# A change to a kernel

A Trainium2 kernel in raw Bass. Each change is traced through the code before it is run; then its result is given, and at the end why.

## The inputs

From the reference program:

~~~python
D_MODEL = 1024
BATCH = 1
SEQ = 256
DEPTH = 2
CHUNK = 64
N_MEM = 256
NORM_EPS = 1e-6
NEG_BIG = -1e30
GATE_CLIP = 60.0
MIX_WIDTH = D_MODEL
POOL_WIDTH = MIX_WIDTH // 2
POOL_WINDOWS = (2, 4, 8, 16)
POOL_GROUPS = len(POOL_WINDOWS)
POOL_GROUP_DIM = POOL_WIDTH // POOL_GROUPS
REC_WIDTH = MIX_WIDTH - POOL_WIDTH
REC_EXPAND = 128
REC_HEADS = REC_WIDTH // REC_EXPAND
REC_HEAD_DIM = REC_WIDTH // REC_HEADS
ATT_HEADS = 16
ATT_HEAD_DIM = MIX_WIDTH // ATT_HEADS
BAND_CHUNKS = 8
BAND = (BAND_CHUNKS + 1) * CHUNK
REL_CLIP = 256
MEM_HEADS = 4
MEM_HEAD_DIM = D_MODEL // MEM_HEADS
FF_DIM = 4 * D_MODEL
N_EVEN = (DEPTH + 1) // 2
N_ODD = DEPTH // 2
N_A_LAYERS = DEPTH // 2
N_B_LAYERS = DEPTH - N_A_LAYERS
HEAD_DIM = 64
SB_HEADS = D_MODEL // HEAD_DIM
SWA_Q_HEADS = D_MODEL // HEAD_DIM
SWA_KV_HEADS = 4
SWA_GROUP = SWA_Q_HEADS // SWA_KV_HEADS
WINDOW = 128
Q_BLOCK = 128
D_FF = 2816
ROPE_THETA = 10000.0
RMS_EPS = 1e-6
FFN_RES_SCALE = 0.5
def setup_inputs(seed=0):
    out = dict(first_inputs(seed))
    for name, value in second_inputs(seed + 1).items():
        if name != "x":
            out[name + "_2"] = value
    return out
def setup_inputs(seed=0):
    import zlib
    import numpy as np
    out = dict(_drawn_inputs(seed))
    spreads = {}
    factors = {'rec_out_gain': 2.774,
     'rel_bias': 4.163,
     'ffn1_norm_2': 8.0,
     'mix_norm_2': 8.0,
     'ffn2_norm_2': 8.0,
     'kv_norm_2': 8.0,
     'swa_sinks_2': 200.0,
     'final_norm_2': 23.749}
    for name, (base, spread) in spreads.items():
        noise = np.random.default_rng([zlib.crc32(name.encode()), seed]).standard_normal(out[name].shape)
        drawn = base * np.exp(spread * noise) if base else spread * noise
        out[name] = __import__('jax').numpy.asarray(drawn.astype(out[name].dtype))
    for name, factor in factors.items():
        out[name] = (out[name] * factor).astype(out[name].dtype)
    return out
~~~

## The kernel

This version passes the check below. Parts that the changes do not touch are left out, as marked.

~~~python
from contextlib import ExitStack
import numpy as np
import concourse.bass as bass
from concourse import mybir
P = 128
S = 256
TB = S // P
D = 1024
KT = D // P
CH = 256
RAW = 3
RING = 3
AHEAD = RING - 1
# ... lines 14 to 17 left out
FF = 4096
DFF = 2816
LEVELS = (64, 32, 16, 8, 4, 2, 1)
POOL_WINDOWS = (2, 4, 8, 16)
GATE_CLIP = 60.0
N_NORMS = 24
WARM_START, WARM_POST, WARM_ADD, WARM_BLOCK = 20, 21, 8, 3
PAIRS = 8
PARTS = ("v0", "q0", "k0", "q1", "k1", "q2", "k2", "v1", "q3", "k3", "v2", "v3")
SCORES_BEHIND = {3: 0, 4: 1, 5: 2, 6: 3, 7: 4, 8: 5, 10: 6, 11: 7}
# ... lines 28 to 37 stand in the diff
    t["ident"] = np.eye(P)
    t["after"] = (i[:, None] > i[None, :])
    t["upto"] = (i[:, None] <= i[None, :])
    span, pair = [], []
    for m in LEVELS:
        half = (i // m) % 2
# ... lines 44 to 48 left out
        same = (i[:, None] // (2 * m)) == (i[None, :] // (2 * m))
        pair.append(same & (half[:, None] == 0) & (half[None, :] == 1))
    t["span"] = np.concatenate(span, 1)
    t["pair"] = np.concatenate(pair, 1)
# ... lines 53 to 87 left out
def build(nc, a, out):
# ... lines 89 to 94 left out
    X = mybir.AxisListType.X
    ctx = ExitStack()
    def sb(name, shape, dt=f32):
        return ctx.enter_context(nc.sbuf_tensor(name, shape, dt))
    def sem(name):
        return ctx.enter_context(nc.semaphore(name))
    with ctx:
        raw = sb("raw", [P, RAW, 2048])
        w_hi = sb("w_hi", [P, RING, 2048], f32r)
# ... lines 104 to 113 stand in the diff
        ident = sb("ident", [P, P])
        zeros = sb("zeros", [P, 512], bf16)
        stat = sb("stat", [P, 8, 2 * N_NORMS])
        eps = sb("eps", [P, 3])
        ident_b = sb("ident_b", [P, P], bf16)
        unseen_b = sb("unseen_b", [P, P], bf16)
        arena = sb("arena", [P, 15872])
        Y = ctx.enter_context(nc.psum_tensor("Y", [P, 4, 512], f32))
        C = ctx.enter_context(nc.psum_tensor("C", [P, 4, 512], f32))
        used = [0]
        def room(cols, start=None):
            at = used[0] if start is None else start
# ... lines 126 to 128 left out
        def tiles(ap, n):
            return ap.rearrange("p (a b) -> p a b", a=n)
# ... lines 131 to 134 left out
        both = [tiles(room(4 * S), 4) for _ in range(2)]
# ... lines 136 to 157 left out
        SEEN = 3 * P
        front = room(2 * SEEN + 4 * S)
        pr_all = room(3 * 2 * SEEN)
        pT_all = room(3 * 2 * S)
        bias = [front[:, 2 * SEEN + i * 2 * S:2 * SEEN + (i + 1) * 2 * S] for i in range(2)]
        sc = [front[:, i * SEEN:(i + 1) * SEEN] for i in range(2)]
        pr = [pr_all[:, i * 2 * S:(i + 1) * 2 * S] for i in range(3)]
        pT = [pT_all[:, i * 2 * S:(i + 1) * 2 * S] for i in range(3)]
# ... lines 166 to 172 left out
        rot = [room(2 * S) for _ in range(2)]
        kdup = tiles(room(4 * S), 4)
        mem_kT = tiles(room(8 * S, rope_at), 8)
        pair_pr = [tiles(pr_all[:, i * 2 * SEEN:(i + 1) * 2 * SEEN], 2) for i in range(3)]
        head_pT = [pT_all[:, i * SEEN:(i + 1) * SEEN] for i in range(4)]
        band_sc = sc + [room(SEEN) for _ in range(2)]
# ... lines 179 to 184 stand in the diff
        chunk_done = sem("chunk_done")
        cols_copied = sem("cols_copied")
        up_used = sem("up_used")
        y_ready = sem("y_ready")
        squared = sem("squared")
        guessed = sem("guessed")
        x_ready = sem("x_ready")
        xn_ready = sem("xn_ready")
        xt_ready = sem("xt_ready")
        at_hi = sem("at_hi")
# ... lines 195 to 200 stand in the diff
        act_seq = sem("act_seq")
        dve_seq = sem("dve_seq")
        tokens_in = [sem(f"tokens_in{b}") for b in range(TB)]
        mem_in, ident_in = sem("mem_in"), sem("ident_in")
        setup = sem("setup")
        out_done = sem("out_done")
# ... lines 207 to 233 left out
        turned, rotated = sem("turned"), sem("rotated")
# ... lines 235 to 290 left out
        for l in range(2):
# ... lines 292 to 298 left out
            if l == 0:
                net += [("norm", "at"), ("kv_cols", kv_cols, kv_to), ("norm", "same")]
        net += [("norm", "out")]
        N_REL, N_GLU = FF // CH, DFF // CH
        def counts(s):
            if s[0] == "norm":
                return dict(norm=1, rms=s[1] != "same", xn=2, turned=4 * (s[1] != "out"))
            if s[0] == "post":
                return dict(norm=1, rms=1, x=2)
            if s[0] == "meanwhile":
                return dict(norm=2, rms=2, x=2, xn=2, turned=4, chunk=len(s[1]), copied=len(s[1]))
            if s[0] == "add":
                return dict(x=2)
            if s[0] == "cols":
                return dict(chunk=len(s[1]), copied=len(s[1]))
            if s[0] == "even_cols":
                return dict(norm=1, rms=1, xn=2, turned=4, chunk=len(s[1]), copied=len(s[1]))
# ... lines 316 to 324 stand in the diff
                return dict(head=2 * PAIRS, ctx=PAIRS)
            if s[0] == "att":
                return dict(chunk=16, copied=12, y=1, ctx=PAIRS, head=2 * PAIRS * (s[1] == "band"))
            if s[0] == "kv_cols":
                return dict(chunk=len(s[1]), copied=len(s[1]), rot=1)
            if s[0] == "q_cols":
# ... lines 331 to 337 stand in the diff
                so_far[k] += v
        N_CHUNKS = so_far["chunk"]
        REL_TURNS, GLU_TURNS = (N_REL - 2) // 3, (N_GLU - 2) // 2
        gain_done = []
        for s, at in before:
            if s[0] in ("post", "meanwhile"):
                gain_done.append((x_ready, at.x + TB))
            if s[0] in ("norm", "even_cols", "meanwhile"):
# ... lines 346 to 352 stand in the diff
        def stick_bank(h):
# ... lines 354 to 359 stand in the diff
        def att_pair(k, i):
            return hid_pairs[k][:, i, :] if i < 6 else (at_h, at_l)[k][:, i, :]
        def part_bank(i):
            return Y[:, i % 2, :]
        def att_bank(p):
            return Y[:, 2 + p % 2, 0:S] if p < 5 else C[:, (p - 5) % 2, 0:S]
# ... lines 366 to 369 left out
        block = ctx.enter_context(nc.Block())
        @block.sync
        def _(sp):
# ... lines 373 to 380 left out
            for s, at in before:
# ... lines 382 to 395 left out
                elif s[0] == "relu_ff":
                    l, end = s[1], n + 2 * N_REL - 1
                    load(col("w_ff1", l, 0), n % RAW, n)
                    with nc.sync.Fori(0, (N_REL - 1) // 3) as t:
                        for j in range(3):
                            up, down = n + 1 + 2 * j, n + 2 + 2 * j
# ... lines 402 to 404 left out
                elif s[0] == "swiglu":
# ... lines 406 to 408 left out
                    with nc.sync.Fori(0, (N_GLU - 1) // 2) as t:
                        for j in range(2):
                            gate = n + 2 + 3 * j
# ... lines 412 to 415 left out
                elif s == ("norm", "out"):
                    for b in range(TB):
                        sp.wait_ge(xn_ready, at.xn + b + 1)
                        sp.dma_start(out[0, b * P:(b + 1) * P, :], xn[:, b, :]).then_inc(out_done, 16)
            sp.wait_ge(out_done, 16 * TB)
        @block.gpsimd
        def _(pool):
# ... lines 423 to 433 left out
            for s, at in before:
# ... lines 435 to 439 left out
                if s[0] == "even_cols":
                    pool.dma_start(lb, a["rec_lb_logits"][0].partition_broadcast(P)).then_inc(lb_in, 16)
                    pool.wait_ge(chunk_done, at.chunk + 2)
                    for i in range(2):
                        pool.dma_start(pool_c[i], a["pool"][:, i * 4 * S:(i + 1) * 4 * S]).then_inc(pool_in, 16)
                    pool.wait_ge(chunk_done, at.chunk + 4)
# ... lines 446 to 459 left out
                elif s[0] == "att" and s[1] == "band":
# ... lines 461 to 464 left out
                    def load_bias(p):
                        if p >= 2:
                            pool.wait_ge(scores_scaled, at.head + 2 * p - 2)
# ... lines 468 to 491 left out
        def _(act):
# ... lines 493 to 499 left out
            def hi(n, t=None):
                if n >= N_CHUNKS:
                    return
                step = (lambda k, v: v) if t is None else (lambda k, v: t * k + v)
                act.wait_ge(loaded[n % RAW], step(6 // RAW * 16, 16 * (n // RAW + 1)))
                if n >= RING:
                    act.wait_ge(chunk_done, step(6, n - RING + 1))
                nc.scalar.activation(w_hi[:, n % RING, :], raw[:, n % RAW, :], ACT.Copy).then_inc(hi_split, 1)
            def guess(src, b, at):
                j = 2 * at.rms + b
                nc.scalar.activation(xn[:, b, :], src, ACT.Square, accum_out=stat[:, 0, j:j + 1]).then_inc(squared, 1)
# ... lines 511 to 526 left out
            def norm_hi(to, at, banks, blocks=range(TB)):
                for b in blocks:
                    for h in range(2):
                        act.wait_ge(xt_ready, at.turned + 2 * b + h + 1)
                        nc.scalar.activation((mem_h if to == "mem" else at_h)[:, 4 * h:4 * h + 4, b * P:(b + 1) * P],
                                             tiles(banks[:, 2 * b + h, :], 4), ACT.Copy).then_inc(at_hi, 1)
# ... lines 533 to 553 left out
            def post(at, behind_rows):
                for b in range(TB):
                    if b == 0:
                        act.wait_ge(y_ready, at.y)
                    else:
                        if behind_rows:
                            hi(at.chunk - 1 + AHEAD)
                        act.wait_ge(chunk_done, at.chunk)
                    guess(Y[:, 2 * b:2 * b + 2, :], b, at)
            def copied(i, specs, to, at):
                act.wait_ge(chunk_done, at.chunk + i + 1)
                f = ACT.Silu if specs is even_cols and i < 2 else ACT.Copy
                nc.scalar.activation(to[i], tiles(C[:, i % 4, :], 2), f).then_inc(cols_copied, 1)
            def part_copied(i, kind, at):
                act.wait_ge(chunk_done, at.chunk + i + 1)
# ... lines 569 to 571 left out
                nc.scalar.activation(to, src, ACT.Copy, scale=size).then_inc(cols_copied, 1)
            def meanwhile(specs, to, at, behind_rows):
# ... lines 574 to 576 left out
                for i in range(n):
# ... lines 578 to 580 left out
                    copied(i, specs, to, at)
# ... lines 582 to 585 left out
            def cols(specs, to, at):
                for i in range(len(specs)):
                    hi(at.chunk + i + AHEAD)
                    copied(i, specs, to, at)
            def kv_cols_(to, at):
                for i in range(2):
                    hi(at.chunk + i + AHEAD)
                    if i == 1:
                        norm_hi("mem", at, C)
                    act.wait_ge(chunk_done, at.chunk + i + 1)
                    nc.scalar.activation(to[i], tiles(Y[:, 2 + i, :], 2), ACT.Copy).then_inc(cols_copied, 1)
            def rows(at, first):
                for i in range(first, 3):
# ... lines 599 to 611 stand in the diff
                hi(n + AHEAD)
                act.wait_ge(chunk_done, n + 1)
                nc.scalar.activation(relu[0], front_bank(same), ACT.Relu).then_inc(cols_copied, 1)
                act.wait_ge(cols_copied, at.copied + 1)
                nc.scalar.activation(full[0], relu[0], ACT.Square).then_inc(front_ready, 1)
                hi(n + 1 + AHEAD)
                front_out(at).then_inc(hid_hi, 1)
                units(1)
                hi(n + 2 + AHEAD)
                def two(j, t=None):
                    hi(n + 1 + 2 * j + AHEAD, t)
                    units(j + 1, t)
                    hi(n + 2 + 2 * j + AHEAD, t)
                with nc.scalar.Fori(0, REL_TURNS) as t:
                    for j in range(1, 4):
                        two(j, t)
                for j in range(1 + 3 * REL_TURNS, N_REL - 1):
                    two(j)
                hi(n + 2 * N_REL - 1 + AHEAD)
            def swiglu(at):
# ... lines 632 to 639 stand in the diff
                hi(n + 1 + AHEAD)
                def three(j, t=None):
                    b = n + 2 + 3 * j + AHEAD
                    hi(b, t)
                    gate(j + 1, t)
                    if j == 0:
# ... lines 646 to 649 left out
                with nc.scalar.Fori(0, GLU_TURNS) as t:
                    for j in range(1, 3):
                        three(j, t)
                for j in range(1 + 2 * GLU_TURNS, N_GLU - 1):
                    three(j)
                hi(n + 3 * N_GLU - 1 + AHEAD)
            def contexts(i, at, kind):
                if kind == "stick":
                    act.wait_ge(weights_used, 2 * i + 2)
                else:
                    act.wait_ge(probs_used, at.head + (i + 1 if kind == "mem" else 2 * i + 2))
                if kind == "mem":
                    nc.scalar.activation(at_h[:, 2 * i:2 * i + 2, :], tiles(ctx_bank(kind, i), 2), ACT.Copy).then_inc(ctx_hi, 1)
                elif kind == "band":
                    nc.scalar.activation(tiles(att_pair(0, i), 2), backwards(att_bank(i)), ACT.Copy).then_inc(ctx_hi, 1)
                elif kind == "stick":
                    nc.scalar.activation(att_pair(0, i), att_bank(i), ACT.Copy).then_inc(ctx_hi, 1)
                else:
                    nc.scalar.activation(at_h[:, i, :], ctx_bank(kind, i), ACT.Copy).then_inc(ctx_hi, 1)
            def softmax(heads, at):
                h0 = at.head
                for i in range(heads + 4):
# ... lines 672 to 680 left out
                    if 2 <= i < heads + 2:
# ... lines 682 to 685 left out
                        nc.scalar.activation(pT[k % 2], C[:, 2 + k % 2, :], ACT.Copy).then_inc(probs_copied, 1)
# ... lines 687 to 735 left out
            def even_cols_(specs, to, at):
                f = f_t.rearrange(flat)
                for i in range(len(specs)):
# ... lines 739 to 760 left out
                    elif i == 8:
                        act.wait_ge(lb_scaled, 1)
                        nc.scalar.activation(xn[:, 0, :], xn[:, 0, :], ACT.Ln, bias=1.0).then_inc(gates_ln, 1)
# ... lines 764 to 767 left out
            def even(at):
# ... lines 769 to 787 left out
                for b in range(TB):
                    act.wait_ge(rec_turned, b + 1)
                    nc.scalar.activation(at_h[:, 4:8, b * P:(b + 1) * P], tiles(C[:, b, :], 4), ACT.Copy).then_inc(rec_hi, 1)
# ... lines 791 to 827 left out
        def _(dve):
# ... lines 829 to 834 left out
            def lo(n, t=None):
                if n >= N_CHUNKS:
                    return
                dve.wait_ge(hi_split, n + 1 if t is None else t * 6 + (n + 1))
                V.tensor_tensor(w_lo[:, n % RING, :], raw[:, n % RAW, :], w_hi[:, n % RING, :].bitcast(f32),
                                ALU.subtract).then_inc(lo_split, 1)
# ... lines 841 to 845 left out
            def rms(b, at):
                j = 2 * at.rms + b
                guess, v4, part, r = (stat[:, k, j:j + 1] for k in (2, 3, 4, 6))
# ... lines 849 to 862 left out
            def norm_scale(to, at, blocks=range(TB)):
                for b in blocks:
                    src = mem_x[:, b, :] if to == "mem" else x[:, b, :]
                    scaled(src, b, at, to == "same").then_inc(xn_ready, 1)
            def norm_lo(to, at, banks, blocks=range(TB)):
                h, l = (mem_h, mem_l) if to == "mem" else (at_h, at_l)
                for b in blocks:
                    for k in range(2):
                        dve.wait_ge(at_hi, at.turned + 2 * b + k + 1)
                        part = (slice(None), slice(4 * k, 4 * k + 4), slice(b * P, (b + 1) * P))
                        V.tensor_tensor(l[part], tiles(banks[:, 2 * b + k, :], 4), h[part].bitcast(f32),
                                        ALU.subtract).then_inc(at_lo, 1)
# ... lines 875 to 889 left out
            def post_add(b):
                V.tensor_tensor(x[:, b, :], x[:, b, :], xn[:, b, :], ALU.add).then_inc(x_ready, 1)
# ... lines 892 to 927 left out
            def add(factor, at, blocks=range(TB)):
                for b in blocks:
                    if b == 0:
                        dve.wait_ge(y_ready, at.y)
                    else:
                        dve.wait_ge(chunk_done, at.chunk)
                    V.scalar_tensor_tensor(x[:, b, :], Y[:, 2 * b:2 * b + 2, :].rearrange(flat), factor, x[:, b, :],
                                           ALU.mult, ALU.add).then_inc(x_ready, 1)
            def cols(first, n, at):
                for i in range(first, n):
# ... lines 938 to 947 stand in the diff
                lo(n + AHEAD)
                front_out(at, hid_hi, at.hid_hi + 1)
                lo(n + 1 + AHEAD)
                units(1)
                lo(n + 2 + AHEAD)
                def two(j, t=None):
                    lo(n + 1 + 2 * j + AHEAD, t)
                    units(j + 1, t)
                    lo(n + 2 + 2 * j + AHEAD, t)
                with nc.vector.Fori(0, REL_TURNS) as t:
                    for j in range(1, 4):
                        two(j, t)
                for j in range(1 + 3 * REL_TURNS, N_REL - 1):
                    two(j)
            def swiglu(at):
                n = at.chunk
# ... lines 964 to 971 stand in the diff
                    V.tensor_tensor(hid_l[:, j % 2, :], full[j % 2], hid_h[:, j % 2, :].bitcast(f32),
                                    ALU.subtract).then_inc(hid_lo, 1)
                lo(n + AHEAD)
                lo(n + 1 + AHEAD)
# ... lines 976 to 984 stand in the diff
                    units(j + 1, t)
                    lo(b + 2, t)
                three(0)
                with nc.vector.Fori(0, GLU_TURNS) as t:
                    for j in range(1, 3):
                        three(j, t)
                for j in range(1 + 2 * GLU_TURNS, N_GLU - 1):
                    three(j)
            def contexts(i, at, kind):
                dve.wait_ge(ctx_hi, at.ctx + i + 1)
                if kind == "mem":
                    V.tensor_tensor(at_l[:, 2 * i:2 * i + 2, :], tiles(ctx_bank(kind, i), 2),
                                    at_h[:, 2 * i:2 * i + 2, :].bitcast(f32), ALU.subtract).then_inc(ctx_lo, 1)
                elif kind == "band":
                    V.tensor_tensor(tiles(att_pair(1, i), 2), backwards(att_bank(i)), tiles(att_pair(0, i).bitcast(f32), 2),
                                    ALU.subtract).then_inc(ctx_lo, 1)
                elif kind == "stick":
                    V.tensor_tensor(att_pair(1, i), att_bank(i), att_pair(0, i).bitcast(f32), ALU.subtract).then_inc(ctx_lo, 1)
                else:
                    V.tensor_tensor(at_l[:, i, :], ctx_bank(kind, i), at_h[:, i, :].bitcast(f32),
                                    ALU.subtract).then_inc(ctx_lo, 1)
            def softmax(heads, at):
                h0 = at.head
                for i in range(heads + 5):
                    if i < heads:
                        two = slice(2 * i, 2 * i + 2)
# ... lines 1011 to 1013 left out
                        V.reduce_max(a_stat[:, 4, two], tiles(C[:, i % 2, :], 2), X).then_inc(scores_scaled, 1)
# ... lines 1015 to 1054 left out
            def shares(kind, p, at):
                four = slice(4 * p, 4 * p + 4)
                dve.wait_ge(probs_ready, at.head + 2 * p + 2)
# ... lines 1058 to 1060 left out
            def probs_out(p, at):
                for h in (2 * p, 2 * p + 1):
                    dve.wait_ge(probs_turned, at.head + h + 1)
                    if h >= 4:
                        dve.wait_ge(probs_used, at.head + h - 3)
# ... lines 1066 to 1108 left out
            def rope_(t, c, done, bank=None):
                turned_to = Y[:, c if bank is None else bank, :]
                cos, sin = (rope[:, i:i + 1, :].broadcast_to([P, 2, S]) for i in range(2))
                dve.wait_ge(turned, done + c + 1)
# ... lines 1113 to 1116 left out
                V.tensor_tensor(halves(t, c), tiles(rot[0], 2), tiles(rot[1], 2), ALU.add).then_inc(rotated, 1)
# ... lines 1118 to 1133 left out
            def even_cols_(n, at):
                f = f_t.rearrange(flat)
                by_block = lambda t: t[:, None, :].broadcast_to([P, TB, 512])
                for i in range(n):
                    lo(at.chunk + i + AHEAD)
                    if i == 0:
                        dve.wait_ge(lb_in, 16)
                        V.tensor_tensor(lb, lb, lb, ALU.subtract).then_inc(lb_shifted, 1)
# ... lines 1142 to 1146 left out
                    elif i == 3:
                        dve.wait_ge(cols_copied, at.copied + 4)
# ... lines 1149 to 1159 left out
                    elif i == 6:
                        dve.wait_ge(gates_exp, 1)
                        again(V.scalar_tensor_tensor(soft_f, f, 0.0, soft_f, ALU.min, ALU.subtract))
                        V.tensor_tensor(key, soft_f, f, ALU.subtract).then_inc(keys_shared, 1)
                    elif i == 7:
                        V.tensor_tensor(tiles(xn[:, 0, :], 2), tiles(exp_f, 2), by_block(lb), ALU.mult).then_inc(lb_scaled, 1)
                        dve.wait_ge(keys_exp, 1)
                        V.tensor_tensor(tiles(key, 2), tiles(key, 2), by_block(not_lb), ALU.mult).then_inc(keys_ready, 1)
                    elif i == 8:
                        dve.wait_ge(gates_ln, 1)
                        dve.wait_ge(keys_shared, 1)
                        V.tensor_tensor(f, soft_f, xn[:, 0, :], ALU.add).then_inc(decays_ready, 1)
            def even(at):
# ... lines 1173 to 1210 left out
                for b in range(TB):
                    r = h_stat[:, 6, 4 * b:4 * b + 4][:, :, None].broadcast_to([P, 4, P])
                    again(V.tensor_tensor(tiles(xn[:, b, 0:512], 4), tiles(C[:, 2 + b, :], 4), r, ALU.mult))
                    V.tensor_tensor(xn[:, b, 0:512], xn[:, b, 0:512], g_t[:, b, :], ALU.mult).then_inc(rec_normed, 1)
                lo(at.chunk + AHEAD)
                for b in range(TB):
                    dve.wait_ge(rec_hi, b + 1)
                    part = (slice(None), slice(4, 8), slice(b * P, (b + 1) * P))
                    V.tensor_tensor(at_l[part], tiles(C[:, b, :], 4), at_h[part].bitcast(f32), ALU.subtract).then_inc(rec_lo, 1)
# ... lines 1220 to 1262 left out
        def _(pe):
            mm = nc.tensor.matmul
            def split_ready(n, t=None):
                pe.wait_ge(lo_split, n + 1 if t is None else t * 6 + (n + 1))
            def front_part(n, h, l, b, to, split, passes=range(3)):
                wh, wl = (w[:, n % RING, :].rearrange("p (k c) -> p k c", k=KT) for w in (w_hi, w_lo))
                part = slice(b * P, (b + 1) * P)
                for j in passes:
                    if j == 1:
                        split_ready(n)
                    elif j == 0:
                        pe.wait_ge(hi_split, n + 1)
                    for k in range(KT):
                        if j != 1 and k % 4 == 0:
                            pe.wait_ge(at_hi if j == 0 else at_lo, split + 2 * b + k // 4 + 1)
                        still, moving = ((h, wh), (h, wl), (l, wh))[j]
                        last = mm(to[:, b * S:(b + 1) * S], still[:, k, part], moving[:, k, :],
                                  start=j == 0 and k == 0, stop=j == 2 and k == KT - 1)
                return last
            def front_one(n, to, at, banks):
                front_part(n, at_h, at_l, 0, to, at.turned - 4, range(2))
                turn_block(1, at.xn, banks)
                front_part(n, at_h, at_l, 0, to, at.turned - 4, [2])
                front_part(n, at_h, at_l, 1, to, at.turned - 4).then_inc(chunk_done, 1)
            def front_turn(at):
# ... lines 1288 to 1296 stand in the diff
                    pe.wait_ge(at_lo, split + 1)
                wh, wl = (w[:, n % RING, :].rearrange("p (k c) -> p k c", k=KT) for w in (w_hi, w_lo))
                for i in some:
                    part = slice(i * P, (i + 1) * P)
                    to = bank[:, i * S:(i + 1) * S]
                    if kind == "T":
                        passes = [((wh[:, k, part], h[:, k, :]), (wh[:, k, part], l[:, k, :]), (wl[:, k, part], h[:, k, :]))
                                  for k in range(KT)]
                    else:
                        passes = [((h[:, k, part], wh[:, k, :]), (h[:, k, part], wl[:, k, :]), (l[:, k, part], wh[:, k, :]))
                                  for k in range(KT)]
                    order = [(k, j) for k in range(KT) for j in range(3)]
                    if split is not None:
                        order = [(k, j) for j in ((0, 2, 1) if kind == "T" else (0, 1, 2)) for k in range(KT)]
                    for step, (k, j) in enumerate(order):
                        if split is not None and step % 4 == 0 and (kind == "N" or i == 0) and step // KT != 1:
                            pe.wait_ge(at_hi if step < KT else at_lo, split + (2 * i if kind == "N" else 2) + k // 4 + 1)
                        last = mm(to, *passes[k][j], start=step == 0, stop=step == 3 * KT - 1)
                if 1 in some:
                    last.then_inc(chunk_done, 1)
            def row_chunk(n, h, l, first, end, t=None, blocks=range(TB)):
                split_ready(n, t)
                wh, wl = (w[:, n % RING, :].rearrange("p (k c) -> p k c", k=2) for w in (w_hi, w_lo))
                for b in blocks:
                    for k in range(2):
                        part = slice(b * P, (b + 1) * P)
                        for still, moving, j in ((h[k], wh, 0), (h[k], wl, 1), (l[k], wh, 2)):
                            for half in range(2):
                                last = mm(Y[:, 2 * b + half, :], still[:, part], moving[:, k, half * 512:(half + 1) * 512],
                                          start=first and k == 0 and j == 0, stop=end and k == 1 and j == 2)
                    if b == 1:
                        last.then_inc(chunk_done, 1)
                    elif end:
                        last.then_inc(y_ready, 1)
            def cols(specs, at, some=None):
                for i in range(len(specs)) if some is None else some:
                    kind, src = specs[i][3:]
                    if i >= 4:
                        pe.wait_ge(cols_copied, at.copied + i - 3)
                    h, l = (mem_h, mem_l) if src == "mem" else (at_h, at_l)
                    col_chunk(at.chunk + i, kind, h, l, C[:, i % 4, :], split=at.turned - 4 if src == "at" and i == 0 else None)
            def meanwhile(specs, at, blocks):
                n = len(specs) if len(specs) == 2 else len(specs) - 1
                pe.wait_ge(cols_copied, at.copied)
# ... lines 1341 to 1344 left out
            def rows(at, some, of=None):
# ... lines 1346 to 1348 left out
                for r in some:
                    if of is not None:
                        pe.wait_ge(ctx_lo, at.ctx + (r - 3 if of == "mem" else 2 * r - 6))
                    if r < 2:
                        chunk(r)
                if 3 in some:
# ... lines 1355 to 1357 left out
            def turn_block(b, ready, banks):
                pe.wait_ge(xn_ready, ready)
                for h in range(2):
                    for k in range(4):
                        last = nc.tensor.transpose(banks[:, 2 * b + h, k * P:(k + 1) * P],
                                                   xn[:, b, (4 * h + k) * P:(4 * h + k + 1) * P], ident[:])
                    last.then_inc(xt_ready, 1)
            def norm(at, banks, doubled=False, warm=False, blocks=range(TB)):
                for b in blocks:
# ... lines 1367 to 1370 left out
                    turn_block(b, at.xn + b + 1, banks)
            def stay_warm(n):
                for _ in range(n):
                    mm(C[:, 3, :], zeros[:, 0:P], zeros[:], start=True, stop=True)
            def hidden(slot):
                return [[t[:, slot, k * S:(k + 1) * S] for k in range(2)] for t in (hid_h, hid_l)]
# ... lines 1377 to 1392 stand in the diff
                        up(j + 1, t)
                        down(j, t)
                for j in range(1 + 3 * REL_TURNS, N_REL - 1):
                    up(j + 1)
                    down(j)
                down(N_REL - 1, end=True)
# ... lines 1399 to 1407 stand in the diff
                split = at.turned - 4
                front_part(n, h, l, 0, Y[:, 0, :], split)
                if same:
                    rope_keys(at)
                front_part(n + 1, h, l, 0, Y[:, 1, :], split, range(2))
                if not same:
                    turn_block(1, at.xn, C)
# ... lines 1415 to 1423 stand in the diff
                with nc.tensor.Fori(0, GLU_TURNS) as t:
                    for j in range(1, 3):
                        gate_up(j + 1, t)
                        down(j, t)
                for j in range(1 + 2 * GLU_TURNS, N_GLU - 1):
                    gate_up(j + 1)
                    down(j)
                down(N_GLU - 1, end=True)
            def half_of(t, h):
                return t[64 * (h % 2):64 * (h % 2) + 64, h // 2, :]
            def softmax(heads, at):
                h0 = at.head
                pe.wait_ge(cols_copied, at.copied)
                for i in range(heads + 3):
                    if i < heads:
                        if i >= 2:
                            pe.wait_ge(probs_ready, h0 + i - 1)
                        for b in range(TB):
                            for k in range(2):
                                last = mm(C[:, i % 2, b * S:(b + 1) * S], qT[:, 2 * i + k, b * P:(b + 1) * P],
# ... lines 1444 to 1462 left out
                pe.wait_ge(ctx_lo, at.ctx + 2)
# ... lines 1464 to 1471 left out
            def turns(p, at):
                for h in (2 * p, 2 * p + 1):
                    pe.wait_ge(probs_scaled, at.head + h + 1)
                    if h >= 2:
                        pe.wait_ge(probs_copied, at.head + h - 1)
# ... lines 1477 to 1487 left out
            def pairs(at):
                h0 = at.head
                pe.wait_ge(cols_copied, at.copied)
                for i in range(PAIRS + 3):
                    if i < PAIRS:
                        if i >= 2:
                            pe.wait_ge(scores_scaled, h0 + 2 * i - 2)
                        if i < 2:
                            pe.wait_ge(rotated, at.rot - 3 if i == 0 else at.rot)
# ... lines 1497 to 1499 left out
                    if i >= 3:
# ... lines 1501 to 1504 left out
                        elif k >= 2:
                            pe.wait_ge(ctx_lo, at.ctx + k - 1)
                        context(k, ctx_bank("pair", k), lambda h: h // 4, probs_used)
                pe.wait_ge(ctx_lo, at.ctx + 6)
# ... lines 1509 to 1527 left out
            def att(kind, specs, at):
                n, c0 = at.chunk, at.copied
                def att_rows(r, blocks=range(TB)):
                    pe.wait_ge(ctx_lo, at.ctx + 2 * r + 2)
# ... lines 1532 to 1535 left out
                for j in range(14):
                    if j < 12:
                        if j >= 2:
                            pe.wait_ge(cols_copied, c0 + j - 1)
# ... lines 1540 to 1543 left out
                    else:
                        if j == 12:
                            pe.wait_ge(cols_copied, c0 + 12)
                            pe.wait_ge(ctx_lo, at.ctx + 5)
                        att_rows(j - 12)
                    for p in CONTEXTS_BEHIND.get(j, ()):
                        pe.wait_ge(cols_copied, c0 + PARTS.index(f"v{p // 2}") + 1)
                        pe.wait_ge(weights_ready if kind == "stick" else probs_copied, (0 if kind == "stick" else at.head) + 2 * p + 2)
                        if p in (5, 6):
                            pe.wait_ge(weights_ready if kind == "stick" else scores_scaled, 14 if kind == "stick" else at.head + 16)
                        if 2 <= p < 5 or p == 7:
                            pe.wait_ge(ctx_lo, at.ctx + p - 1)
                        context(p, att_bank(p), lambda h: h, weights_used if kind == "stick" else probs_used)
                    if j in SCORES_BEHIND:
                        p = SCORES_BEHIND[j]
                        pe.wait_ge(cols_copied, c0 + PARTS.index(f"k{p // 2}") + 1)
                        if kind == "stick":
                            stick_scores(p)
                        else:
                            if p >= 1:
                                pe.wait_ge(scores_scaled, at.head + 2 * p)
# ... lines 1565 to 1573 left out
            def rope_(t, c, bank):
                mm(Y[:, bank, :], turn_c, halves(t, c), start=True, stop=True).then_inc(turned, 1)
            def rope_keys(at):
                pe.wait_ge(cols_copied, at.copied)
# ... lines 1578 to 1585 left out
            def q_cols_(specs, at):
                n = len(specs)
                for i in range(n + 1):
                    if i < n:
                        cols(specs, at, [i])
                    if i >= 1:
                        pe.wait_ge(cols_copied, at.copied + i)
                        rope_(qT, i - 1, i - 1)
            def double(at):
                pe.wait_ge(rotated, at.rot)
# ... lines 1596 to 1599 left out
            def even_cols_(specs, at):
                for i in range(len(specs)):
# ... lines 1602 to 1604 left out
                    elif i == 6:
                        pe.wait_ge(at_lo, at.turned + 4)
                        pe.wait_ge(pool_in, 32)
                        pe.wait_ge(cols_copied, at.copied + 6)
# ... lines 1609 to 1626 left out
            def even(at):
                pe.wait_ge(decays_ready, 1)
                pe.wait_ge(keys_copied, 1)
                for l in range(2 + len(LEVELS)):
# ... lines 1631 to 1642 left out
                    if l == 0:
                        pe.wait_ge(cols_copied, at.copied)
                        for b in range(TB):
                            part = slice(b * P, (b + 1) * P)
# ... lines 1647 to 1662 left out
                for b in range(TB):
                    for h in range(4):
                        head = slice(h * P, (h + 1) * P)
# ... lines 1666 to 1733 left out
~~~

## The check

Each version is built for the chip and then run in the instruction-level simulator with its race detector on. The run must end, and the outputs must be finite and agree with the reference within bounds. A version can fail by a data race, a semaphore race, a deadlock, NaN or inf, wrong values, a read of memory that it has not written, or a refusal by the build. The simulator fills memory that was never written with NaN and refuses most reads of bytes that still belong to an earlier tile.

## Change 1, to the kernel above

~~~diff
--- before.py
+++ after.py
@@ -28,10 +28,10 @@
 TURNS_BEHIND = {4: 0, 5: 1, 6: 2, 7: 3, 8: 4, 9: 5, 11: 6, 12: 7}
 CONTEXTS_BEHIND = {5: (0,), 6: (1,), 8: (2,), 9: (3,), 11: (4,), 12: (5,), 13: (6, 7)}
 class Counts:
-    def __init__(self, norm, rms, xn, turned, x, y, chunk, copied, hid, hid_hi, up, head, ctx, rot, front):
+    def __init__(self, norm, rms, xn, turned, x, y, chunk, copied, hid, hid_hi, up, head, ctx, rot, front, summed):
         self.norm, self.rms, self.xn, self.turned, self.x, self.y = norm, rms, xn, turned, x, y
         self.chunk, self.copied = chunk, copied
-        self.hid, self.hid_hi, self.up, self.head, self.ctx, self.rot, self.front = hid, hid_hi, up, head, ctx, rot, front
+        self.hid, self.hid_hi, self.up, self.head, self.ctx, self.rot, self.front, self.summed = hid, hid_hi, up, head, ctx, rot, front, summed
 def constants():
     i = np.arange(P)
     t = {}
@@ -104,10 +104,9 @@
         w_lo = sb("w_lo", [P, RING, 2048], f32r)
         x = sb("x", [P, TB, D])
         xn = sb("xn", [P, TB, D])
-        at_h = sb("at_h", [P, KT, S], f32r)
-        at_l = sb("at_l", [P, KT, S], f32r)
-        mem_h = sb("mem_h", [P, KT, S], f32r)
-        mem_l = sb("mem_l", [P, KT, S], f32r)
+        at_hl = sb("at_hl", [P, KT, 2, S], f32r)
+        mem_hl = sb("mem_hl", [P, KT, 2, S], f32r)
+        at_h, at_l, mem_h, mem_l = (t[:, :, i, :] for t in (at_hl, mem_hl) for i in range(2))
         hid_h = sb("hid_h", [P, 3, 2 * S], f32r)
         hid_l = sb("hid_l", [P, 3, 2 * S], f32r)
         gain = sb("gain", [P, 2, D])
@@ -179,6 +178,7 @@
         swa_sc = sc + [front[:, i * SEEN:(i + 1) * SEEN] for i in (2, 3)]
         relu = [front[:, i * 2 * S:(i + 1) * 2 * S] for i in range(3)]
         full = pr
+        total = pT
         loaded = [sem(f"loaded{i}") for i in range(RAW)]
         hi_split = sem("hi_split")
         lo_split = sem("lo_split")
@@ -195,6 +195,7 @@
         at_lo = sem("at_lo")
         first_gain_in = sem("first_gain_in")
         gains_in = [sem(f"gains_in{i}") for i in range(2)]
+        gate_summed, up_summed = sem("gate_summed"), sem("up_summed")
         front_ready, front_turned, front_hi = sem("front_ready"), sem("front_turned"), sem("front_hi")
         hid_hi = sem("hid_hi")
         hid_lo = sem("hid_lo")
@@ -316,9 +317,9 @@
             if s[0] == "rows":
                 return dict(chunk=4, y=1)
             if s[0] == "relu_ff":
-                return dict(chunk=2 * N_REL, y=1, copied=N_REL, hid=N_REL, hid_hi=N_REL, front=1)
+                return dict(chunk=2 * N_REL, y=1, copied=N_REL, hid=N_REL, hid_hi=N_REL, front=1, summed=N_REL - 1)
             if s[0] == "swiglu":
-                return dict(chunk=3 * N_GLU, y=1, copied=N_GLU, up=N_GLU - 1, hid=N_GLU, front=1)
+                return dict(chunk=3 * N_GLU, y=1, copied=N_GLU, up=N_GLU - 1, hid=N_GLU, front=1, summed=N_GLU - 1)
             if s[0] == "softmax":
                 return dict(head=s[1], ctx=4)
             if s[0] == "pairs":
@@ -331,7 +332,7 @@
                 return dict(chunk=len(s[1]), copied=len(s[1]), rot=len(s[1]))
             return {}
         before, so_far = [], dict(norm=0, rms=0, xn=0, turned=0, x=0, y=0, chunk=0, copied=0, hid=0,
-                                  hid_hi=0, up=0, head=0, ctx=0, rot=0, front=0)
+                                  hid_hi=0, up=0, head=0, ctx=0, rot=0, front=0, summed=0)
         for s in net:
             before.append((s, Counts(**so_far)))
             for k, v in counts(s).items():
@@ -346,7 +347,7 @@
                 gain_done.append((xn_ready, at.xn + TB))
         def behind_post(at):
             return Counts(at.norm + 1, at.rms + 1, at.xn, at.turned, at.x + 2, at.y, at.chunk, at.copied, at.hid,
-                          at.hid_hi, at.up, at.head, at.ctx, at.rot, at.front)
+                          at.hid_hi, at.up, at.head, at.ctx, at.rot, at.front, at.summed)
         SEEN_BLOCKS = ((0, P), (P, SEEN))
         def backwards(ap):
             return ap.rearrange("p (a b) -> p a b", b=P)[:, :, ::-1]
@@ -354,6 +355,8 @@
             return C[:, h % 4, :]
         def score_bank(h):
             return C[:, h % 2, :] if h // 2 % 2 == 0 else Y[:, 2 + h % 2, :]
+        def halves_of(pair):
+            return C[:, 2 * pair:2 * pair + 2, :].rearrange("p i (a n) -> p i n a", a=2)
         def front_bank(same):
             return C[:, 3, :] if same else Y[:, 0, :]
         hid_pairs = [t.rearrange("p a (b c) -> p (a b) c", c=S) for t in (hid_h, hid_l)]
@@ -599,13 +602,13 @@
                     hi(at.chunk + i + AHEAD)
             def front_out(at):
                 act.wait_ge(front_turned, at.front + 1)
-                return nc.scalar.activation(hid_h[:, 0, :], C[:, 0, :], ACT.Copy)
+                return nc.scalar.activation(hid_h[:, 0, :], Y[:, 2, :], ACT.Copy)
             def relu_ff(at, same):
                 n = at.chunk
                 def units(j, t=None):
                     step = (lambda v: v) if t is None else (lambda v: t * 3 + v)
-                    act.wait_ge(chunk_done, n + 2 * j if t is None else t * 6 + (n + 2 * j))
-                    nc.scalar.activation(relu[j % 3], C[:, j % 3, :], ACT.Relu).then_inc(cols_copied, 1)
+                    act.wait_ge(up_summed, step(at.summed + j))
+                    nc.scalar.activation(relu[j % 3], total[j % 3], ACT.Relu).then_inc(cols_copied, 1)
                     act.wait_ge(cols_copied, step(at.copied + j + 1))
                     nc.scalar.activation(full[j % 3], relu[j % 3], ACT.Square)
                     nc.scalar.activation(hid_h[:, j % 3, :], relu[j % 3], ACT.Square).then_inc(hid_hi, 1)
@@ -632,8 +635,8 @@
                 n = at.chunk
                 def gate(j, t=None):
                     step = (lambda k, v: v) if t is None else (lambda k, v: t * k + v)
-                    act.wait_ge(chunk_done, step(6, n + 3 * j))
-                    nc.scalar.activation(relu[j % 2], C[:, 2 * (j % 2), :], ACT.Silu).then_inc(cols_copied, 1)
+                    act.wait_ge(gate_summed, step(2, at.up + j))
+                    nc.scalar.activation(relu[j % 2], total[0], ACT.Silu).then_inc(cols_copied, 1)
                 hi(n + AHEAD)
                 act.wait_ge(chunk_done, n + 1)
                 nc.scalar.activation(relu[0], Y[:, 0, :], ACT.Silu).then_inc(cols_copied, 1)
@@ -938,10 +941,12 @@
                     lo(at.chunk + i + AHEAD)
             def front_out(at, turned_hi, count):
                 dve.wait_ge(turned_hi, count)
-                V.tensor_tensor(hid_l[:, 0, :], C[:, 0, :], hid_h[:, 0, :].bitcast(f32), ALU.subtract).then_inc(hid_lo, 1)
+                V.tensor_tensor(hid_l[:, 0, :], Y[:, 2, :], hid_h[:, 0, :].bitcast(f32), ALU.subtract).then_inc(hid_lo, 1)
             def relu_ff(at):
                 n = at.chunk
                 def units(j, t=None):
+                    dve.wait_ge(chunk_done, n + 2 * j if t is None else t * 6 + (n + 2 * j))
+                    V.reduce_sum(tiles(total[j % 3], 2), halves_of(j % 2), X).then_inc(up_summed, 1)
                     dve.wait_ge(hid_hi, at.hid_hi + j + 1 if t is None else t * 3 + (at.hid_hi + j + 1))
                     V.tensor_tensor(hid_l[:, j % 3, :], full[j % 3], hid_h[:, j % 3, :].bitcast(f32),
                                     ALU.subtract).then_inc(hid_lo, 1)
@@ -964,8 +969,10 @@
                 def units(j, t=None):
                     step = (lambda k, v: v) if t is None else (lambda k, v: t * k + v)
                     dve.wait_ge(chunk_done, step(6, n + 3 * j + 1))
+                    V.reduce_sum(tiles(total[1], 2), halves_of(1), X).then_inc(up_summed, 1)
                     dve.wait_ge(cols_copied, step(2, at.copied + j + 1))
-                    up = C[:, 2 * (j % 2) + 1, :]
+                    dve.wait_ge(up_summed, step(2, at.summed + j))
+                    up = total[1]
                     V.tensor_tensor(full[j % 2], up, relu[j % 2], ALU.mult)
                     V.tensor_tensor(hid_h[:, j % 2, :], up, relu[j % 2], ALU.mult).then_inc(up_used, 1)
                     dve.wait_ge(up_used, step(2, at.up + j))
@@ -976,9 +983,16 @@
                 dve.wait_ge(chunk_done, n + 2)
                 dve.wait_ge(cols_copied, at.copied + 1)
                 V.tensor_tensor(full[0], Y[:, 1, :], relu[0], ALU.mult).then_inc(front_ready, 1)
+                def gate(j, t=None):
+                    step = (lambda k, v: v) if t is None else (lambda k, v: t * k + v)
+                    dve.wait_ge(chunk_done, step(6, n + 3 * j))
+                    if j >= 2:
+                        dve.wait_ge(cols_copied, step(2, at.copied + j))
+                    V.reduce_sum(tiles(total[0], 2), halves_of(0), X).then_inc(gate_summed, 1)
                 def three(j, t=None):
                     b = n + 2 + 3 * j + AHEAD
                     lo(b, t)
+                    gate(j + 1, t)
                     if j == 0:
                         front_out(at, front_hi, at.up // (N_GLU - 1) + 1)
                     lo(b + 1, t)
@@ -1288,9 +1302,20 @@
                 pe.wait_ge(front_ready, at.front + 1)
                 for b in range(TB):
                     for k in range(2):
-                        last = nc.tensor.transpose(C[:, 0, k * S + b * P:k * S + (b + 1) * P],
+                        last = nc.tensor.transpose(Y[:, 2, k * S + b * P:k * S + (b + 1) * P],
                                                    full[0][:, b * S + k * P:b * S + (k + 1) * P], ident[:])
                 last.then_inc(front_turned, 1)
+            def pair_chunk(n, hl, pair, t=None, some=range(2)):
+                split_ready(n, t)
+                wh, wl = (w[:, n % RING, :].rearrange("p (k c) -> p k c", k=KT) for w in (w_hi, w_lo))
+                for i in some:
+                    part = slice(i * P, (i + 1) * P)
+                    to = C[:, 2 * pair + i, :]
+                    for k in range(KT):
+                        mm(tiles(to, 2), wh[:, k, part], hl[:, k, :, :], start=k == 0, stop=False)
+                        last = mm(to[:, S:2 * S], wl[:, k, part], hl[:, k, 0, :], start=False, stop=k == KT - 1)
+                if 1 in some:
+                    last.then_inc(chunk_done, 1)
             def col_chunk(n, kind, h, l, bank, t=None, split=None, some=range(2)):
                 split_ready(n, t)
                 if split is not None:
@@ -1377,16 +1402,16 @@
             def relu_ff(at, same):
                 n = at.chunk
                 def up(j, t=None):
-                    col_chunk(n + 2 * j - 1, "T", at_h, at_l, C[:, j % 3, :], t)
+                    pair_chunk(n + 2 * j - 1, at_hl, j % 2, t)
                 def down(j, t=None, end=False):
                     pe.wait_ge(hid_lo, at.hid + j + 1 if t is None else t * 3 + (at.hid + j + 1))
                     row_chunk(n + 2 * N_REL - 1 if end else n + 2 * j + 2, *hidden(j % 3), t is None and j == 0, end, t)
                 if same:
                     pe.wait_ge(cols_copied, at.copied)
                 front_one(n, front_bank(same), at, Y if same else C)
-                col_chunk(n + 1, "T", at_h, at_l, C[:, 1, :], some=[0])
+                pair_chunk(n + 1, at_hl, 1, some=[0])
                 front_turn(at)
-                col_chunk(n + 1, "T", at_h, at_l, C[:, 1, :], some=[1])
+                pair_chunk(n + 1, at_hl, 1, some=[1])
                 down(0)
                 with nc.tensor.Fori(0, REL_TURNS) as t:
                     for j in range(1, 4):
@@ -1399,9 +1424,14 @@
             def swiglu(at, same):
                 n = at.chunk
                 h, l = (mem_h, mem_l) if same else (at_h, at_l)
+                hl = mem_hl if same else at_hl
                 def gate_up(j, t=None):
-                    col_chunk(n + 3 * j - 1, "T", h, l, C[:, 2 * (j % 2), :], t)
-                    col_chunk(n + 3 * j, "T", h, l, C[:, 2 * (j % 2) + 1, :], t)
+                    if j >= 2:
+                        pe.wait_ge(gate_summed, at.up + j - 1 if t is None else t * 2 + (at.up + j - 1))
+                    pair_chunk(n + 3 * j - 1, hl, 0, t)
+                    if j >= 2:
+                        pe.wait_ge(up_summed, at.summed + j - 1 if t is None else t * 2 + (at.summed + j - 1))
+                    pair_chunk(n + 3 * j, hl, 1, t)
                 def down(j, t=None, end=False):
                     pe.wait_ge(hid_lo, at.hid + j + 1 if t is None else t * 2 + (at.hid + j + 1))
                     row_chunk(n + 3 * N_GLU - 1 if end else n + 3 * j + 4, *hidden(j % 2), t is None and j == 0, end, t)
@@ -1415,9 +1445,9 @@
                 front_part(n + 1, h, l, 0, Y[:, 1, :], split, [2])
                 front_part(n, h, l, 1, Y[:, 0, :], split).then_inc(chunk_done, 1)
                 front_part(n + 1, h, l, 1, Y[:, 1, :], split).then_inc(chunk_done, 1)
-                col_chunk(n + 2, "T", h, l, C[:, 2, :])
+                pair_chunk(n + 2, hl, 0)
                 front_turn(at)
-                col_chunk(n + 3, "T", h, l, C[:, 3, :])
+                pair_chunk(n + 3, hl, 1)
                 if at.rot > 0:
                     pe.wait_ge(rotated, at.rot)
                 down(0)
~~~

### Trace

1. The hunks in order.
- `Counts`, `counts`, `so_far`, `behind_post`: new counter `summed`, +15 per `relu_ff` (N_REL = 4096/256 = 16) and +10 per `swiglu` (N_GLU = 2816/256 = 11).
- `at_hl`, `mem_hl` [128, 8, 2, 256] f32r replace four tensors. `at_h`, `at_l`, `mem_h`, `mem_l` become views with step 512 over k.
- `total = pT`: three SBUF buffers of 512 columns in `pT_all`.
- New semaphores `gate_summed`, `up_summed`.
- `halves_of(pair)`: C banks 2·pair and 2·pair+1, viewed as [p, i, n, a].
- ACT and DVE `front_out`, PE `front_turn`: `C[:, 0, :]` becomes `Y[:, 2, :]`.
- ACT `relu_ff.units` waits on `up_summed` and reads `total[j % 3]`. ACT `swiglu.gate` waits on `gate_summed` and reads `total[0]`.
- DVE `relu_ff.units` sums `halves_of(j % 2)` into `total[j % 3]`. DVE `swiglu` sums `halves_of(1)` into `total[1]` and, in a new `gate`, `halves_of(0)` into `total[0]`.
- PE `pair_chunk` is new and writes `C[:, 2 * pair + i, :]`.
- PE `relu_ff.up` uses pair `j % 2`. `swiglu.gate_up` uses pairs 0 and 1 with new waits.

2. Space and views. 8·2·256·4 = 16384 bytes per tensor, twice, equals the four old tensors of 8192 bytes. The slices `[:, k, part]` and `[:, 4 * h:4 * h + 4, ...]` stay legal on the views, with partitions still in dim 0. Any flattening of `at_h` would sit in lines left out.

3. The sum in `pair_chunk`. The first matmul moves `hl[:, k, :, :]`, 2·256 = 512 columns, into one whole bank: columns 0..255 collect wh·h and 256..511 collect wh·l. The second adds wl·h onto 256..511. `start=k == 0` stands only on the first, which writes all 512 columns. By the Trainium skill, "PSUM — Partial Sum Buffer", that matmul clears the bank's bits and sets them on the columns it writes, so the 15 later matmuls accumulate. `halves_of` puts a (step 256) innermost, and the reduce gives `total[i·256 + n]` = all three products, the layout `col_chunk` left in one bank. One PSUM input and an fp32 SBUF output are legal on DVE.

4. Which pair do PE and DVE use in `relu_ff` inside the hardware loop? REL_TURNS = (16 − 2)//3 = 4. The body is traced once with j = 1, 2, 3, so `up(j + 1, t)` has fixed j = 2, 3, 4 and pairs 0, 1, 0 on every trip. The true unit is J = 3t + j. The old `j % 3` equals J % 3 on every trip. The new `j % 2` does not equal J % 2 when t is odd.
- Before the loop: J = 1, pair 1.
- t = 0: J = 2, 3, 4, pairs 0, 1, 0.
- t = 1: J = 5, 6, 7, pairs 0, 1, 0.
- t = 3: J = 11, 12, 13, pairs 0, 1, 0.
- Tail `range(13, 15)`: J = 14 pair 0, J = 15 pair 1.

DVE's `units(j + 1, t)` has the same fixed j, so writer and reader agree on the pair. The same pair is used twice in a row at J = 4→5, 7→8, 10→11 and 13→14.

5. What holds PE's next write of a pair behind DVE's reduce? `up` in `relu_ff` has only `split_ready(n, t)`. PE order is up(J+1), down(J). `down(J)` waits `hid_lo >= at.hid + J + 1`, raised at the end of DVE `units(J)`, after `hid_hi`, which follows ACT's wait on `up_summed >= at.summed + J`. So up(J+2) comes after reduce(J). That covers alternating pairs. For J = 4→5 PE runs up(4), down(3), up(5), and down(3) covers only reduce(3). The `hid_lo` chain leaves this case open.

6. Does `split_ready` close it? up(5) is chunk n + 9 (j = 2, t = 1: n + 3 + 6) and waits `lo_split >= n + 10`, which is `lo(n + 9)`. DVE's `two(3, t=0)` runs `lo(n + 1 + 6 + 2)` = lo(n + 9), then `units(4)`, then lo(n + 10). So lo(n + 9) precedes reduce(4) on DVE and says nothing about it. lo(n + 9) waits for hi(n + 9), which waits `chunk_done >= n + 7`. The chunks finish in the order n (front), n+1 up(1), n+2 down(0), n+3 up(2), n+4 down(1), n+5 up(3), n+6 down(2), n+7 up(4), n+8 down(3). A count of n + 7 is down(2), and reduce(4) waits `chunk_done >= n + 8`, up(4). The write of C banks 0 and 1 by up(5) has no semaphore path from the read by reduce(4). The 24·2 matmuls of down(3) give the reduce time to finish, so values may survive, but the two accesses are unordered. The same holds at J = 13→14: up(14) is chunk n + 27, and lo(n + 27) stands ahead of `units(13)` in `two(3, t=3)`.

7. `total` in `relu_ff`. reduce(J) writes `total[J % 3]`, last read by ACT's Relu at J − 3. DVE waited on `hid_hi` of J − 3 in its own `units`, and that increment follows ACT's `cols_copied` wait after the Relu. The first read follows `up_summed >= at.summed + 1`, so written bytes are read.

8. `Y[:, 2, :]`. `front_turn` writes it, ACT and DVE read it, and `down(0)` waits `hid_lo >= at.hid + 1`, raised by DVE's `front_out`, before `row_chunk` writes banks 0..3. With `same`, `turn_block(1, ...)` fills Y[2], Y[3]. `front_part` for b = 1 waits `at_lo >= split + 4`, so their readers finish before `front_turn`. In `swiglu` with `same`, `rope_keys` writes Y banks chosen in lines left out, and `pe.wait_ge(rotated, at.rot)` comes after `front_turn`. The printed lines do not decide that case.

9. First `pair_chunk` of `relu_ff`, pair 1, banks C[2], C[3]. With `same`, the front sits in C[3]. `some=[0]` writes C[2], and `some=[1]` writes C[3] after `front_turn` waits on `front_ready`, which follows the Relu read of C[3]. Without `same`, C[2] and C[3] held transposes already released by the `at_lo` waits of step 8. up(2) into C[0], C[1] lies behind the same waits.

10. `swiglu`. GLU_TURNS = 4 with step 2, and the pairs are fixed. `gate_summed` rises 10 times per stage, as `at.up` does. `gate_up(J)` waits `gate_summed >= at.up + J − 1` and `up_summed >= at.summed + J − 1`, which are the reduces of J − 1. `total[0]` is rewritten behind `cols_copied >= at.copied + j`, the Silu of j − 1. `total[1]` is read behind `up_summed` and rewritten after the `up_used` wait of the previous unit. All `up_summed` and `gate_summed` increments come from DVE alone, so no wait can be met by a different source. On deadlock, `gate(1)` needs chunk n + 2, which needs lo(n + 2), issued earlier. `front_turn` needs `front_ready`, raised before `three(0)`. No cycle appears.

11. Weighing. The unordered pair in step 6, PE's matmuls of up(5) into C banks 0 and 1 against DVE's `reduce_sum` of unit 4, comes from the printed waits and does not depend on the schedule. It is met in the first `relu_ff`, at the start of loop trip t = 1. The open `rope_keys` question of step 8 is only possible and rests on unseen lines. Values, counts and operands check out elsewhere. The forecast is a data race on PSUM.

Verdict before the run: it fails with a data race (chance of passing: 6 in 100).

### Result

The version failed with a data race.

~~~text
PsumBankConflict: PSUM bank conflict (core 0): PE WRITE(C) and the earlier DVE READ(C) both use PSUM bank 4, partitions 0-31, and nothing orders them: the earlier instruction is DVE instruction #193 and engine PE is only synchronized with DVE instructions through #192.
Prior Instruction I-3007 : DVE TensorReduce wait:S[chunk_done]>=R[DVE_tmp_2988] out=[dt.float32@arena_set+10752:[[15872, 128], [1, 512]]] in=[dt.float32@C_set:[[2048, 128], [512, 2], [1, 256], [256, 2]]] op=AluOpType.add axis=AxisListType.X  update:S[up_summed]++1
Current Instruction I-6453 :  PE Matmult wait:S[lo_split]>=R[PE_tmp_6450] out=[dt.float32@C_set:[[2048, 128], [1, 512]]] in=[dt.float32r@at_hl_set:[[4096, 128], [1, 512]], dt.float32r@w_hi_set+4096:[[6144, 128], [1, 128]]] start_tensor_calc=True stop_tensor_calc=False tile_size=(128, 128) tile_position=(0, 0) 
~~~

## Trying a fix

Step 6 found this: I-6453 is `up`'s matmul into pair 0 (bank 4, C's first), waiting only on `lo_split`; I-3007 is `units`' reduce of that pair, DVE #193, with PE ordered through #192. `up` lacks the `up_summed` wait that `gate_up` has.

~~~diff
--- before.py
+++ after.py
@@ -1403,4 +1403,5 @@
                 n = at.chunk
                 def up(j, t=None):
+                    pe.wait_ge(up_summed, at.summed + j - 1 if t is None else t * 3 + (at.summed + j - 1))
                     pair_chunk(n + 2 * j - 1, at_hl, j % 2, t)
                 def down(j, t=None, end=False):
~~~

Each `up(J)`, J from 2 to 15, now follows reduce(J - 1), so repeated pairs at 4 to 5, 7 to 8, 10 to 11 and 13 to 14 are ordered. The count advances 3 per trip. Reduce(J - 1) needs only `up(J - 1)` and earlier work, so no cycle appears; reduce(J) increments only after `up(J)`. The remaining risk is a hidden fault in an alias of `total` or in the use of Y bank 2 by `rope_keys`. Chance of passing: 80 in 100.

The patched version passed the check.

The pass confirms that the added wait closes the reported race, and the check met no deadlock and no other fault; the patched version was not run on a chip. It cures the fault but orders more than needed. Only J = 5, 8, 11 and 14 reuse the pair of J − 1. The other ten of the 14 `up` calls wait for a reduce of the other pair and give up that overlap. No other printed place needs mending.

## Why change 1 failed

The rule is from the Trainium skill, "PSUM — Partial Sum Buffer": two engines must be kept apart per bank and quadrant by semaphore. The old `C[:, j % 3, :]` matched the three-unit body, so the `hid_lo` wait sufficed. An overlap on a chip raises a collision error and spoils the read; only the duration of `down(3)` separates the two (not run).

The trace in hindsight. Steps 4 to 6 decided it: the pair is fixed at trace time, repeats at J = 4→5, and `lo(n + 9)` precedes the reduce.

One count in step 6 is false: `down(3)` issues 24 matmuls (2 blocks, 2 values of k, 3 passes, 2 halves), not 24·2. The ordering argument does not depend on it.

Steps 2 and 8 rested on left-out lines: any flattening of `at_h`, and the Y banks written by `rope_keys`. The patched version leaves both unchanged, so neither trips the check; on a chip, not run. The further repeats at 7→8, 10→11 and 13→14 are the same fault, and the one wait in `up` covers them, in the loop and in the tail.

To carry over. When a change alters the modulus that picks a PSUM bank or buffer inside a `Fori` body traced with fixed j, check whether the units per trip are a multiple of the new modulus. List the banks across the back edge and into the tail, and find the wait that orders each rewrite behind its last reader.
